# A change to a kernel

A Trainium2 kernel in Tile. Each change is traced through the code before it is run; then its result is given, and at the end why.

## The inputs

From the reference program:

~~~python
D_MODEL = 2048
BATCH = 1
SEQ = 256
DEPTH = 1
POOL_WINDOWS = (2, 4, 8, 16)
POOL_GROUPS = 4
POOL_WIDTH = D_MODEL // 2
POOL_GROUP_DIM = POOL_WIDTH // POOL_GROUPS
GLA_HEADS = 4
GLA_KEY_DIM = D_MODEL // 2
GLA_VALUE_DIM = D_MODEL
GLA_HEAD_K = GLA_KEY_DIM // GLA_HEADS
GLA_HEAD_V = GLA_VALUE_DIM // GLA_HEADS
GLA_GATE_RANK = 16
GLA_GATE_TAU = 16.0
GLA_CHUNK = 64
D_FF = -(-8 * D_MODEL // (3 * 256)) * 256
N_BRANCHES = 2
EPS = 1e-6
IN_SIZES = (POOL_WIDTH, GLA_KEY_DIM, GLA_KEY_DIM, GLA_VALUE_DIM, GLA_GATE_RANK, GLA_VALUE_DIM, N_BRANCHES * D_MODEL)
D_IN = sum(IN_SIZES)
DEPTH_2 = 2
MEM_TOKENS = 256
ROPE_THETA = 10000.0
Q_BLOCK = 128
MLA_HEADS = D_MODEL // 256
QK_NOPE_DIM = 128
QK_ROPE_DIM = 64
QK_HEAD_DIM = QK_NOPE_DIM + QK_ROPE_DIM
V_HEAD_DIM = 128
Q_LORA_RANK = D_MODEL // 4
KV_LORA_RANK = D_MODEL // 8
MLA_WIDTH = MLA_HEADS * V_HEAD_DIM
CONV_WIDTH = D_MODEL // 4
CONV_K = 3
MEM_HEADS = 4
MEM_HEAD_DIM = D_MODEL // 16
def setup_inputs(seed=0):
    out = dict(first_inputs(seed))
    for name, value in second_inputs(seed + 1).items():
        if name != "x":
            out[name + "_2"] = value
    return out
def setup_inputs(seed=0):
    import zlib
    import numpy as np
    out = dict(_drawn_inputs(seed))
    spreads = {}
    factors = {'b_branch_gates': 8.0,
     'q_norm_g_2': 8.0,
     'kv_norm_g_2': 8.0,
     'mem_norm_g_2': 8.0,
     'post_norm_g_2': 3.627}
    for name, (base, spread) in spreads.items():
        noise = np.random.default_rng([zlib.crc32(name.encode()), seed]).standard_normal(out[name].shape)
        drawn = base * np.exp(spread * noise) if base else spread * noise
        out[name] = __import__('jax').numpy.asarray(drawn.astype(out[name].dtype))
    for name, factor in factors.items():
        out[name] = (out[name] * factor).astype(out[name].dtype)
    return out
~~~

## The kernel

This version passes the check below. Parts that the changes do not touch are left out, as marked.

~~~python
from contextlib import ExitStack
import numpy as np
import concourse.bacc as bacc
import concourse.bass as bass
import concourse.tile as tile
from concourse import mybir
from concourse.bass_utils import run_bass_kernel_spmd
F32 = mybir.dt.float32
F32R = mybir.dt.float32r
I32 = mybir.dt.int32
U8 = mybir.dt.uint8
AF = mybir.ActivationFunctionType
ALU = mybir.AluOpType
AX = mybir.AxisListType
P = 128
T = 256
D = 2048
EPS = 1e-6
FF = 5632
FF_PARTS = ((0, 16), (16, 16), (32, 12))
LEVELS = (1, 2, 4, 8, 16, 32, 64)
MASK_COLS = 128 + 64 * len(LEVELS)
MLA_SCALE = 192.0 ** -0.5
MEM_SCALE = 128.0 ** -0.5
GATE_ORDER = (4, 5, 6, 7, 0, 1, 2, 3)
CLOSING = ("wout", "fd2", "wo0", "wo1")
LOOK = 3
WARM = 12
PA, PB, PC = 3, 3, 3
GLA_GAP = 26
MLA_GAP = 2
SPLIT_BUFS = 5
RAW_BUFS = 3
SLOTS = 64
INV_FREQ = [float.fromhex(s) for s in (
# ... lines 36 to 42 left out
    "0x1.4b96c00000000p-12 0x1.f1502a0000000p-13 0x1.74eea60000000p-13 0x1.17a8e40000000p-13"
).split()]
def two_pi_pieces(count):
    from fractions import Fraction
    two_pi = 2 * Fraction(31415926535897932384626433832795028841971693993751, 10 ** 49)
    out, rest = [], two_pi
    for _ in range(count):
# ... lines 50 to 52 left out
        while Fraction(2) ** (e + 1) <= rest:
            e += 1
        unit = Fraction(2) ** (e - 11)
        piece = (rest // unit) * unit
        out.append(float(piece))
        rest -= piece
        if rest == 0:
            break
    return out
VECS = (
    [("mix_pre", 16), ("mix_post", 16), ("ffn_pre", 16), ("ffn_post", 16), ("b_gate", 8),
     ("pool_scale", 8), ("gla", 4), ("bg0", 16), ("bg1", 16)]
    + [(f"{n}{l}", w) for l in range(2) for n, w in
       (("pre", 16), ("post", 16), ("mem", 16), ("qn", 4), ("kvn", 2), ("cw0_", 4), ("cw1_", 4), ("cw2_", 4))]
)
VOFF = {}
_o = 0
for _n, _w in VECS:
    VOFF[_n] = (_o, _w)
    _o += _w
NVEC = _o
class Group:
    def __init__(self, name, kind, kt, width, n, host):
        self.name, self.kind, self.kt, self.width, self.n, self.host = name, kind, kt, width, n, host
        self.gk = next(g for g in ((8, 6, 4, 2) if kind == "T" else (4, 2)) if kt % g == 0)
        self.sk = 2 if kind == "N" else 3 if self.gk == 6 else min(4, self.gk)
        self.ng = kt // self.gk
def plan():
    g = []
    def T_(name, kt, n, host):
        g.append(Group(name, "T", kt, 256, n, host))
    def N_(name, kt, width, n, host):
        g.append(Group(name, "N", kt, width, n, host))
    win = lambda i: i["w_in"][0]
    gv = lambda i: np.concatenate([win(i)[:, 5120:5136], win(i)[:, 3072:5120]], axis=1)
    cut = lambda w, o, n: [w[:, o + 256 * c:o + 256 * c + 256] for c in range(n)]
    qk = lambda pair: (lambda i: [win(i)[:, o + 256 * h:o + 256 * h + 256] for h in (2 * pair, 2 * pair + 1) for o in (2048, 1024)])
    N_("gv0", 16, 416, 1, lambda i: [gv(i)[:, :416]])
    T_("qk0", 16, 4, qk(0))
# ... lines 92 to 127 left out
MIXED = ("conv", "conv", "conv", "uqr", "conv", "att", "conv", "att", "conv", "att", "qm", "att", "qm")
def granules():
# ... lines 130 to 132 left out
    def add(g, c):
        for q in range(g.ng):
            out.append(("w_" + g.name, c * g.ng + q, [(g, c, q * g.gk, g.gk, 0)]))
    def bundle(array, row, parts):
        off, items = 0, []
        for g, c in parts:
            items.append((g, c, 0, g.kt, off))
            off += g.kt * g.width
        out.append((array, row, items))
    for g in groups:
        base, l = g.name[:-1], g.name[-1]
        if base == "conv":
            count = {}
            for b in MIXED:
                c = count[b] = count.get(b, -1) + 1
                if b == "att":
                    bundle("w_att" + l, c, [(by_name[n + l], c) for n in ("uqn", "ukn", "ukv")])
                else:
                    add(by_name[b + l], c)
        elif g.name == "wpool":
            bundle("w_wpool", 0, [(g, c) for c in range(4)])
        elif base not in ("uqr", "qm", "uqn", "ukn", "ukv"):
            for c in range(MIXED.count("gate") if base == "gate" else 0, g.n):
                add(g, c)
    return out
def pack(group, inputs):
    out = []
    for w in group.host(inputs):
        w = w.reshape(group.ng, group.gk, P, group.width)
        out.append(w.transpose(0, 2, 1, 3).reshape(group.ng, P, group.gk * group.width))
    return np.concatenate(out, axis=0)
def host_arrays(inputs):
# ... lines 165 to 170 left out
    col = lambda v: v.reshape(-1, P).T
    src = {"mix_pre": f["norm_mix_pre"][0], "mix_post": f["norm_mix_post"][0], "ffn_pre": f["norm_ffn_pre"][0],
           "ffn_post": f["norm_ffn_post"][0], "b_gate": f["b_gate"][0], "pool_scale": f["pool_scale"][0],
           "gla": f["gla_norm"][0], "bg0": f["b_branch_gates"][0, 0], "bg1": f["b_branch_gates"][0, 1]}
    for l in range(2):
        src.update({f"pre{l}": f["pre_norm_g_2"][l], f"post{l}": f["post_norm_g_2"][l], f"mem{l}": f["mem_norm_g_2"][l],
                    f"qn{l}": f["q_norm_g_2"][l], f"kvn{l}": f["kv_norm_g_2"][l]})
        for j in range(3):
            src[f"cw{j}_{l}"] = f["conv_w_2"][l, j]
    arrays["vecs"] = np.ascontiguousarray(np.concatenate([col(src[n]) for n, _ in VECS], axis=1))
    fm = lambda a: np.ascontiguousarray(a[0].reshape(T, 8, 2, P).transpose(1, 3, 2, 0).reshape(8, P, 2 * T))
    arrays["xT"] = fm(f["x"])
    arrays["memT"] = fm(f["mem_2"])
    arrays["wgu"] = np.ascontiguousarray(f["w_gate_up"][0])
    arrays["pos"] = np.ascontiguousarray(f["positions_2"][0].reshape(2, P).T)
    arrays["c_ident"] = np.eye(P, dtype=np.float32)
    j, i = np.arange(P)[:, None], np.arange(P)[None, :]
    masks = [j == i]
    for s in LEVELS:
        up = np.arange(64) // s * 2 * s + s + np.arange(64) % s
        masks.append((j // (2 * s) == up[None] // (2 * s)) & (j // s % 2 == 0))
    arrays["c_masks"] = np.ascontiguousarray(np.concatenate(masks, axis=1).astype(np.float32))
    t = np.arange(T) + 1
    cnt = np.stack([1.0 / np.minimum(t, w) for w in (2, 4, 8, 16)]).astype(np.float32)
    arrays["c_count"] = np.ascontiguousarray(np.broadcast_to(cnt[:, None, None, :], (4, P, 2, T)).reshape(4, P, 2 * T))
    arrays["c_freq"] = np.ascontiguousarray(np.broadcast_to(np.array(INV_FREQ, np.float32)[None], (P, 32)))
    return arrays
def strided(ap, offset, dims):
    return bass.AP(tensor=ap.tensor, offset=ap.offset + offset, ap=[list(ap.ap[0])] + [list(d) for d in dims])
def v2(t):
    return t.rearrange("p (a t) -> p a t", t=T)
class Act:
    def __init__(self, k, name, n):
        self.t = [k.new(f"{name}{s}", F32R) for s in range(n)]
        self.ready = set()
    def both(self, kt):
        return self.t[kt]
    def hi(self, kt):
        return self.t[kt][:, :T]
    def lo(self, kt):
        return self.t[kt][:, T:]
class Kernel:
    def __init__(self, ctx, tc, ins, out):
        self.tc, self.nc, self.ins, self.out = tc, tc.nc, ins, out
        pool = lambda name, bufs, **kw: ctx.enter_context(tc.tile_pool(name=name, bufs=bufs, **kw))
        self.cp = pool("const", 1)
        self.sp = pool("small", 2)
        self.raw = pool("raw", RAW_BUFS)
        self.spl = pool("split", SPLIT_BUFS)
        self.slots = pool("slots", SLOTS)
        self.pm = pool("pmain", 2, space=bass.MemoryType.PSUM)
# ... lines 222 to 225 left out
    def _n(self, name):
        self.uid += 1
        return f"{name}_{self.uid}"
    def new(self, name, dt=F32):
        return self.slots.tile([P, 2 * T], dt, tag="slot", name=self._n(name))
    def aux(self, name="aux"):
        return self.pa.tile([P, 2, T], F32, tag="aux", name=self._n(name))
    def small(self, shape, tag, bufs=4, dt=F32):
        return self.sp.tile(shape, dt, tag=tag, bufs=bufs, name=self._n(tag))
    def vec(self, name, i):
        o = VOFF[name][0]
        return self.vecs[:, o + i:o + i + 1]
    def vecb(self, name, i, n):
        o = VOFF[name][0]
        return self.vecs[:, o + i:o + i + n].unsqueeze(2).to_broadcast([P, n, T])
    @staticmethod
    def tok(ap, n=2):
        return ap.unsqueeze(1).to_broadcast([P, n, T])
    def start(self, gen):
        self.gens.append(gen)
    def advance(self):
        for g in list(self.gens):
            try:
                next(g)
            except StopIteration:
                self.gens.remove(g)
    def need(self, key):
        n = 0
        while key not in self.S:
            n += 1
            assert n < 10000, key
            self.advance()
        return self.S[key]
    def wait(self, key):
        while key not in self.S:
            yield
        return self.S[key]
    def pause(self, n):
        for _ in range(n):
            yield
    def staggered(self, gens, gap):
        active, pending, n = [], list(gens), 0
        while active or pending:
            if pending and n % gap == 0:
                active.append(pending.pop(0))
            n += 1
            for g in list(active):
                try:
                    next(g)
                except StopIteration:
                    active.remove(g)
            yield
    def split(self, act, kt, src, scale=1.0):
        nc = self.nc
        nc.scalar.mul(act.hi(kt), src, scale)
        nc.vector.scalar_tensor_tensor(act.lo(kt), src, scale, act.hi(kt).bitcast(F32), ALU.mult, ALU.subtract)
        act.ready.add(kt)
    def rstd(self, acc, dim, key, urgent=False):
        nc = self.nc
        n = 2
        if not urgent:
            nc.vector.tensor_add(acc[:, :T], acc[:, :T], acc[:, T:2 * T])
            n = 1
            yield from self.pause(2)
        ps = self.aux("st")
        pv = ps[:, 0, 0:2]
        for i in range(2):
            for q in range(n):
                nc.tensor.matmul(pv[:, i:i + 1], acc[:, q * T + i * P:q * T + (i + 1) * P], self.ones[:, 0:1],
                                 start=(i == 0 and q == 0), stop=(q == n - 1), skip_group_check=True)
        ms = self.small([P, 2], "ms")
        nc.vector.tensor_scalar(ms, pv, 1.0 / dim, EPS, ALU.mult, ALU.add)
        rs = self.small([P, 2], "rs_" + key, 1)
        nc.gpsimd.tensor_tensor(rs, ms, self.mhalf, op=ALU.pow)
        dg = self.small([P, 2, P], "diag", 1)
        for i in range(2):
            nc.vector.tensor_scalar(dg[:, i], self.ident, rs[:, i:i + 1], None, ALU.mult)
        yield
        if not urgent:
            yield
        pb = self.aux("rb")
        nc.tensor.matmul(pb[:, 0], self.ones, dg.rearrange("p a b -> p (a b)"), start=True, stop=True)
        if urgent:
            return rs, pb[:, 0]
        rb = self.small([P, T], "rb_" + key, 1)
        nc.scalar.copy(rb, pb[:, 0])
        return rs, rb
    def build_stream(self):
        self.units = []
        self.granules = granules()
        self.loaded = {}
        made = {}
        for gi, (_, _, items) in enumerate(self.granules):
            for g, c, k0, n, off in items:
                ch = made.setdefault((g.name, c), {"g": g, "c": c, "ps": None})
                for k in range(0, n, g.sk):
                    at, m = off + k * g.width, g.sk * g.width
                    u = self.units[-1] if self.units else None
                    if u is None or u["gran"] != gi or u["m"] + m > 1024:
                        u = {"gran": gi, "off": at, "m": 0, "subs": [], "lastg": False}
                        self.units.append(u)
                    u["subs"].append({"ch": ch, "unit": u, "off": u["m"], "kt": k0 + k, "n": g.sk, "last": k0 + k + g.sk >= g.kt})
                    u["m"] += m
            self.units[-1]["lastg"] = True
    def load(self, gi, parts=1):
        if gi >= len(self.granules):
            return
        array, row, items = self.granules[gi]
        t = self.loaded[gi] = self.raw.tile([P, 2048], F32, tag="raw", name=self._n("raw"))
        g, _, _, n, off = items[-1]
        m = (off + n * g.width) // parts
        for q in range(parts):
            self.nc.sync.dma_start(t[:, q * m:(q + 1) * m], self.ins[array][row][:, q * m:(q + 1) * m])
    def do_split(self, i):
        u = self.units[i]
        m = u["m"]
        raw = self.loaded[u["gran"]][:, u["off"]:u["off"] + m]
        wh = u["wh"] = self.spl.tile([P, 1024], F32R, tag="wh", name=self._n("wh"))
        wl = u["wl"] = self.spl.tile([P, 1024], F32R, tag="wl", name=self._n("wl"))
        self.nc.scalar.copy(wh[:, :m], raw)
        self.nc.vector.tensor_sub(wl[:, :m], raw, wh[:, :m].bitcast(F32))
        if u["lastg"]:
            self.load(u["gran"] + RAW_BUFS)
    def do_mm(self, s):
        ch = s["ch"]
        g, c = ch["g"], ch["c"]
        mm = self.nc.tensor.matmul
        w = g.width
        if ch["ps"] is None:
            if g.kt < 8 and g.width == 256:
                ch["ps"] = self.aux("short")
            elif g.name in CLOSING and c == 7:
                ch["ps"] = [self.aux("close") for _ in range(2)]
            else:
                ch["ps"] = self.pm.tile([P, 1024], F32, tag="pm", name=self._n("pm"))
            ch["act"] = self.acts(g.name, c)
        ps, act, wh, wl = ch["ps"], ch["act"], s["unit"]["wh"], s["unit"]["wl"]
        closing = g.name in CLOSING and c == 7
        for kk in range(s["n"]):
            tries = 0
            while s["kt"] + kk not in act.ready:
                tries += 1
                assert tries < 1000, (g.name, s["kt"] + kk)
                self.advance()
        order = [(kk, j) for kk in range(s["n"]) for j in range(2)]
        if closing and s["last"]:
            order.sort(key=lambda a: a[1])
        for kk, j in order:
            kt = s["kt"] + kk
            st, en = kt == 0, kt == g.kt - 1
            o = s["off"] + kk * w
            if g.kt < 8 and w == 256:
                st, out = st and j == 0, ps[:, j]
                js = slice(j * P, (j + 1) * P)
                if g.kind == "N":
                    ops = [(act.hi(kt)[:, js], wh[:, o:o + w]), (act.hi(kt)[:, js], wl[:, o:o + w]), (act.lo(kt)[:, js], wh[:, o:o + w])]
                else:
                    h, l = wh[:, o + j * P:o + (j + 1) * P], wl[:, o + j * P:o + (j + 1) * P]
                    ops = [(h, act.hi(kt)), (h, act.lo(kt)), (l, act.hi(kt))]
# ... lines 385 to 387 left out
            if g.kind == "N":
                out = ps[:, 512 * j:512 * j + w]
                tk = slice(j * P, (j + 1) * P)
                mm(out, act.hi(kt)[:, tk], wh[:, o:o + w], start=st, stop=False)
                mm(out, act.hi(kt)[:, tk], wl[:, o:o + w], start=False, stop=False)
                mm(out, act.lo(kt)[:, tk], wh[:, o:o + w], start=False, stop=en)
                continue
            h, l = wh[:, o + j * P:o + (j + 1) * P], wl[:, o + j * P:o + (j + 1) * P]
            if closing:
                out = ps[j][:, 0]
                mm(out, h, act.hi(kt), start=st, stop=False)
                mm(out, h, act.lo(kt), start=False, stop=False)
                mm(out, l, act.hi(kt), start=False, stop=en)
            else:
                out = ps[:, 512 * j:512 * j + T]
                mm(ps[:, 512 * j:512 * j + 2 * T], h, act.both(kt), start=st, stop=en, skip_group_check=True)
                mm(out, l, act.hi(kt), start=False, stop=en, skip_group_check=True)
        if s["last"]:
            gen = getattr(self, "evac_" + g.name.rstrip("0123456789"))(g.name, c, ps)
            if gen is not None:
                self.start(gen)
            ch["ps"] = None
    def total(self, ps, rb=None, dst=None):
        nc = self.nc
        v = ps.rearrange("p (j x t) -> p j x t", x=2, t=T)
        t = v2(self.new("low"))
        nc.scalar.copy(t, v[:, :, 1])
        d = t if dst is None else dst
        nc.vector.tensor_add(d, v[:, :, 0], t)
        if rb is not None:
            nc.vector.tensor_mul(d, d, self.tok(rb))
        return d
    def run(self):
        self.build_stream()
        self.constants()
        n = len(self.units)
        self.begin()
        for i in range(n):
            if i + LOOK < n:
                self.do_split(i + LOOK)
            for s in self.units[i]["subs"]:
                self.do_mm(s)
            self.advance()
        while self.gens:
            self.advance()
    def constants(self):
        nc, cp, ins = self.nc, self.cp, self.ins
        self.ones = cp.tile([P, P], F32, name="ones")
        nc.gpsimd.memset(self.ones, 1.0)
        self.mhalf = cp.tile([P, 2], F32, name="mhalf")
        nc.gpsimd.memset(self.mhalf, -0.5)
        warm = self.small([P, 1], "warm", 1)
        nc.scalar.activation(warm, self.ones[:, 0:1], AF.Exp)
        ps = self.aux("warm")
        for _ in range(WARM):
            nc.tensor.matmul(ps[:, 0, :P], self.ones, self.ones, start=True, stop=True)
        self.vecs = cp.tile([P, NVEC], F32, name="vecs")
        xs = self.x = [self.new("x") for _ in range(8)]
        x = lambda s: nc.sync.dma_start(xs[s], ins["xT"][s])
        x(0)
        nc.sync.dma_start(self.vecs, ins["vecs"])
        self.load(0, 2)
        x(1)
        x(2)
        self.load(1)
        x(3)
        x(4)
        x(5)
        self.load(2)
        x(6)
        x(7)
        self.ident = cp.tile([P, P], F32, name="ident")
        nc.sync.dma_start(self.ident, ins["c_ident"])
        self.masks = cp.tile([P, MASK_COLS], U8, name="masks")
        for a in range(0, MASK_COLS, 288):
            mf = self.new("maskf")[:, :288]
            nc.sync.dma_start(mf, ins["c_masks"][:, a:a + 288])
            nc.gpsimd.tensor_copy(self.masks[:, a:a + 288], mf)
        self.wgu = [self.new("wgu")[:16] for _ in range(2)]
        for a in range(2):
            nc.sync.dma_start(self.wgu[a], ins["wgu"][:, 512 * a:512 * a + 512])
        self.freq = cp.tile([P, 32], F32, name="freq")
        nc.sync.dma_start(self.freq, ins["c_freq"])
        self.pos = cp.tile([P, 2], I32, name="pos")
        nc.sync.dma_start(self.pos, ins["pos"])
    def begin(self):
        nc, cp = self.nc, self.cp
        h = self.S["h_b1"] = Act(self, "h", 16)
        def pair(q):
            for kt in (2 * q, 2 * q + 1):
                self.split(h, kt, v2(self.x[kt // 2])[:, kt % 2], self.vec("mix_pre", kt))
        for q in range(LOOK):
            pair(q)
            self.do_split(q)
        def rest():
            for q in range(LOOK, 8):
                pair(q)
                yield
        self.start(rest())
        self.hbg = cp.tile([P, 32], F32, name="hbg")
        o = VOFF["bg0"][0]
        nc.vector.tensor_scalar(self.hbg, self.vecs[:, o:o + 32], 0.5, None, ALU.mult)
        self.hgla = cp.tile([P, 4], F32, name="hgla")
        o = VOFF["gla"][0]
        nc.vector.tensor_scalar(self.hgla, self.vecs[:, o:o + 4], 0.5, None, ALU.mult)
        self.start(self.stats_of(self.x, "b1", LOOK))
        self.start(self.rope_tables())
    def stats_of(self, tiles, key, delay=0):
        nc = self.nc
        eng = nc.vector if key == "b1" else nc.gpsimd
        acc = None
        yield from self.pause(delay)
        for s, t in enumerate(tiles):
            sq = self.new("sq")
            nc.scalar.activation(sq, t, AF.Square)
            if acc is None:
                acc = sq
            else:
                eng.tensor_add(acc, acc, sq)
            if s % 2:
                yield
        rs, rb = yield from self.rstd(acc, D, "h")
        self.S["rs_" + key], self.S["rb_" + key] = rs, rb
    def rope_tables(self):
        nc = self.nc
        yield from self.pause(10)
        pf = self.small([P, 2], "posf", 1)
        nc.vector.tensor_copy(pf, self.pos)
        ang = self.small([P, 2, 32], "ang", 1)
        nt = self.small([P, 2, 32], "angn", 1)
        for i in range(2):
            nc.vector.tensor_scalar(ang[:, i], self.freq, pf[:, i:i + 1], None, ALU.mult)
        magic = 12582912.0
        for e, count in ((24, 5), (12, 4), (0, 4)):
            unit = 2.0 ** e
            nc.vector.tensor_scalar(nt, ang, 1.0 / (2 * np.pi * unit), magic, ALU.mult, ALU.add)
            nc.vector.tensor_scalar(nt, nt, magic, None, ALU.subtract)
            for piece in two_pi_pieces(count):
                nc.vector.scalar_tensor_tensor(ang, nt, -piece * unit, ang, ALU.mult, ALU.add)
            yield
        nc.vector.tensor_scalar(ang, ang, 3.1415925, -3.1415925, ALU.min, ALU.max)
        sin = self.small([P, 2, 32], "sin", 1)
        cos = self.small([P, 2, 32], "cos", 1)
        nc.scalar.activation(nt, ang, AF.Abs)
        nc.scalar.activation(sin, ang, AF.Sin)
        nc.scalar.activation(cos, nt, AF.Sin, bias=float(np.pi / 2), scale=-1.0)
        self.S["rope"] = (sin, cos)
    def acts(self, name, c):
        base = name.rstrip("0123456789")
        if base in ("gv", "p", "qk", "ga", "r", "gb"):
            return self.S["h_b1"]
        if base == "wpool":
            return self.need(("d", c))
        if base in ("bra", "brb", "wout"):
            return self.need({"bra": "pool", "brb": "og", "wout": "mix"}[base])
        if base in ("mk", "mv"):
            return self.need("mem_" + name)
        if base == "fu":
            return self.need("h_ffn")
        if base == "fd":
            return self.need("f" + name[2])
        l = name[-1]
        return self.need({"lat": "h_l", "conv": "h_l", "qm": "h_l", "gate": "h_l", "uqn": "qlat", "uqr": "qlat",
                          "ukn": "kvlat", "ukv": "kvlat", "wo": "y"}[base] + l)
    def evac_gv(self, name, c, ps):
        nc = self.nc
        c += int(name[2])
        w = 400 if c == 4 else 416
        rs = yield from self.wait("rs_b1")
        lo, hi = c * 416, c * 416 + w
        if c == 0:
            self.S["v"] = {}
            gl = self.small([P, 2, 16], "glr", 1)
            for i in range(2):
                nc.scalar.mul(gl[:, i], ps[:, 512 * i:512 * i + 16], rs[:, i:i + 1])
            self.start(self.gate_rank(gl))
        for h in range(4):
# ... lines 565 to 567 left out
            for i in range(2):
                if (h, i) not in self.S["v"]:
                    self.S["v"][h, i] = self.new("v")
                nc.scalar.mul(self.S["v"][h, i][:, a - 16 - 512 * h:b - 16 - 512 * h],
                              ps[:, 512 * i + a - lo:512 * i + b - lo], rs[:, i:i + 1])
            if b == 16 + 512 * h + 512:
                self.S["v_done", h] = True
    def gate_rank(self, gl):
        nc = self.nc
        yield
        ps = self.aux("glrT")
        for i in range(2):
            nc.tensor.transpose(ps[:16, 0, i * P:(i + 1) * P], gl[:, i], self.ident)
        yield
        gT = self.cp.tile([16, T], F32, name="glrT")
        nc.scalar.copy(gT, ps[:16, 0])
        self.S["glrT"] = gT
    def evac_qk(self, name, c, ps):
        nc = self.nc
        rb = yield from self.wait("rb_b1")
        h = 2 * int(name[2]) + c // 2
        t = self.new("kq")
        if c % 2 == 0:
            self.total(ps, rb, v2(t))
            self.S["k", h] = t
        else:
            self.total(ps, None, v2(t))
            nc.vector.scalar_tensor_tensor(v2(t), v2(t), 0.0625, self.tok(rb), ALU.mult, ALU.mult)
            self.S["q", h] = t
            if h == 0:
                self.start(self.staggered([self.gla_head(a) for a in range(4)], GLA_GAP))
    def evac_p(self, name, c, ps):
        nc = self.nc
        rb = yield from self.wait("rb_b1")
        p = self.total(ps, rb)
        cnt = self.new("count")
        nc.sync.dma_start(cnt, self.ins["c_count"][c])
        bufs = [v2(self.new("win")) for _ in range(2)]
        yield
        cur = p
        for n in range(c + 1):
            dst, step = bufs[n % 2], 1 << n
            nc.vector.tensor_add(dst[:, :, step:], cur[:, :, step:], cur[:, :, :T - step])
            nc.vector.tensor_copy(dst[:, :, :step], cur[:, :, :step])
            cur = dst
            if n % 2:
# ... lines 614 to 619 left out
        for j in range(2):
            self.split(d, j, cur[:, j])
        self.S["d", c] = d
    def evac_wpool(self, name, c, ps):
        if c == 0:
            self.S["pool"] = Act(self, "pool", 8)
        for j in range(2):
            self.split(self.S["pool"], 2 * c + j, ps[:, j], self.vec("pool_scale", 2 * c + j))
    def gla_head(self, h):
        nc = self.nc
        gT = yield from self.wait("glrT")
        K = yield from self.wait(("k", h))
        Q = yield from self.wait(("q", h))
        pu = self.aux("u")
        for c in range(2):
            o = (2 * (h % 2) + c) * P
            nc.tensor.matmul(pu[:, c], self.wgu[h // 2][:, o:o + P], gT, start=(c == 0), stop=True, skip_group_check=True)
        B, F = self.new("B"), self.new("F")
        nc.gpsimd.memset(B, 0.0)
        at = self.new("at")
        nc.gpsimd.memset(at[:, :384], 0.0)
        yield
        e = self.new("e")
        for c in range(2):
            b = self.vec("b_gate", 2 * h + c)
            nc.vector.tensor_scalar(v2(F)[:, c], pu[:, c], b, 0.0, ALU.add, ALU.min)
            nc.scalar.activation(v2(e)[:, c], pu[:, c], AF.Abs, bias=b)
# ... lines 647 to 651 left out
        W, PS = {}, {}
        def prep(li):
            s = 1 << (li - 1)
            if li > 1:
                q = s // 2
                half = lambda t, o: strided(t, o, [[s, 2 * T // s], [1, q]])
                end = lambda o: strided(F, o, [[s, 2 * T // s], [0, q]])
                nc.vector.tensor_add(half(B, 0), half(B, 0), end(s - 1))
                nc.vector.tensor_add(half(F, q), half(F, q), end(q - 1))
            x, w = self.new("xd"), self.new("w")
            for src, kq, o in ((B, K, 0), (F, Q, s)):
# ... lines 663 to 666 left out
        def products(li):
# ... lines 668 to 670 left out
            for c in range(2):
# ... lines 672 to 674 left out
                for i in range(2):
                    tk = slice(i * P, (i + 1) * P)
                    o = ps[:, 0, i * P:(i + 1) * P]
                    if li:
                        a = v2(w)[:, c, tk]
                        b = strided(w, c * T + i * P + s, [[2 * s, 64 // s], [1, s]])
                        o = o[:, 0:64].rearrange("p (b s) -> p b s", s=s)
                    else:
                        a, b = v2(K)[:, c, tk], v2(Q)[:, c, tk]
                    nc.tensor.matmul(o, a, b, start=(i == 0 and c == 0), stop=(c == 1), skip_group_check=True)
        def keep(li):
            ps = PS.pop(li)
            if li == nlev - 1:
                nc.vector.tensor_copy(at[:, P:2 * P], ps[:, 0, :P])
                return
            s = 1 << max(li - 1, 0)
            dst = [[2 * s, 64 // s], [1, s]] if li else [[1, P]]
            src = [[s, 64 // s], [1, s]] if li else [[1, P]]
            m = strided(self.masks, 64 + 64 * li if li else 0, [[0, 2]] + src)
            nc.vector.copy_predicated(strided(at, s if li else 0, [[2 * P, 2]] + dst), m, strided(ps, 0, [[P, 2]] + src))
        for st in range(nlev + 3):
            if 2 <= st < nlev + 2:
# ... lines 697 to 706 left out
        o = [self.new("o") for _ in range(2)]
        acc = None
        for half in range(2):
            ps = self.aux("o")
            for a in range(2):
                vt = slice((2 * half + a) * P, (2 * half + a + 1) * P)
                nc.tensor.matmul(ps[:, a], v[0][:, vt], at[:, 0:T], start=(a == 0), stop=False, skip_group_check=True)
                nc.tensor.matmul(ps[:, a, P:], v[1][:, vt], at[:, T:T + P], start=False, stop=True, skip_group_check=True)
            yield
            sq = self.new("sq")
            nc.scalar.activation(v2(sq), ps, AF.Square)
            g = self.hgla[:, 2 * half:2 * half + 2].unsqueeze(2).to_broadcast([P, 2, T])
            nc.vector.tensor_mul(v2(o[half]), ps, g)
            if half:
                nc.vector.tensor_add(acc, acc, sq)
            else:
                acc = sq
        _, rb = yield from self.rstd(acc, 512, "o")
        for half in range(2):
            nc.vector.tensor_mul(v2(o[half]), v2(o[half]), self.tok(rb))
        self.S["o", h] = o
    def evac_bra(self, name, c, ps):
        self.S["ya", c] = self.total(ps)
    def evac_brb(self, name, c, ps):
        self.S["yb", c] = self.total(ps)
    def evac_r(self, name, c, ps):
# ... lines 733 to 739 left out
        yield
        nc.vector.scalar_tensor_tensor(t, t, 1.0, z, ALU.add, ALU.mult)
        o = yield from self.wait(("o", c // 2))
        nc.vector.tensor_mul(t, t, v2(o[c % 2]))
        yield
        for j in range(2):
            self.split(self.S["og"], 2 * c + j, t[:, j])
    def gate(self, c, ps, b):
        nc = self.nc
        z = self.total(ps, self.S["rb_b1"])
        yield
        t = v2(self.new("th"))
        for j in range(2):
            o = 16 * b + 2 * c + j
            nc.scalar.activation(t[:, j], z[:, j], AF.Tanh, scale=0.5, bias=self.hbg[:, o:o + 1])
        yield
        return t
    def evac_ga(self, name, c, ps):
        t = yield from self.gate(c, ps, 0)
        ya = self.S["ya", c]
        self.nc.vector.scalar_tensor_tensor(ya, t, 1.0, ya, ALU.add, ALU.mult)
    def evac_gb(self, name, c, ps):
        nc = self.nc
        if c == 0:
            self.S["mix"] = Act(self, "mix", 16)
        t = yield from self.gate(c, ps, 1)
        nc.vector.scalar_tensor_tensor(t, t, 1.0, self.S.pop(("yb", c)), ALU.add, ALU.mult)
        nc.vector.tensor_add(t, t, self.S.pop(("ya", c)))
        yield
        for j in range(2):
            self.split(self.S["mix"], 2 * c + j, t[:, j], 0.5)
    def post(self, c, ps, gain, nxt, add=None):
        nc = self.nc
        if c == 0:
            self.mg, self.acc = [], self.new("acc")
        m = self.new("mg")
        self.mg.append(m)
        if c < 7:
            y = self.total(ps) if ps is not None else add
            yield
            sq = v2(self.new("sq") if c else self.acc)
            nc.scalar.activation(sq, y, AF.Square)
            yield
            nc.vector.tensor_mul(v2(m), y, self.vecb(gain, 2 * c, 2))
            if c:
                nc.vector.tensor_add(v2(self.acc), v2(self.acc), sq)
            return
        ys = []
        for j in range(2):
            y = ps[j][:, 0]
            if add is not None:
                nc.vector.tensor_add(add[:, j], add[:, j], y)
                y = add[:, j]
            sq = self.new("sq")[:, :T]
            nc.scalar.activation(sq, y, AF.Square)
            nc.vector.tensor_add(self.acc[:, j * T:(j + 1) * T], self.acc[:, j * T:(j + 1) * T], sq)
            ys.append(y)
        for j in range(2):
            nc.vector.tensor_scalar(v2(m)[:, j], ys[j], self.vec(gain, 14 + j), None, ALU.mult)
        self.start(self.finish_post(nxt))
    def finish_post(self, nxt):
# ... lines 801 to 805 left out
        yield
        _, rb = yield from self.rstd(self.acc, D, "post", True)
        scale = lambda s: nc.vector.tensor_mul(v2(mg[s]), v2(mg[s]), self.tok(rb))
        if not nxt:
            scale(0)
            for s in range(8):
                if s < 7:
                    scale(s + 1)
                (nc.vector if s % 2 else nc.gpsimd).tensor_add(x[s], x[s], mg[s])
                nc.sync.dma_start(self.out[s], x[s])
            return
        kts = lambda st: (2 * st, 2 * st + 1)
        for st in range(10):
            if st < 8:
                scale(st)
                nc.gpsimd.tensor_add(x[st], x[st], mg[st])
            if 1 <= st <= 8:
                for kt in kts(st - 1):
# ... lines 824 to 831 left out
    def evac_wout(self, name, c, ps):
        if c == 0:
            self.x = [self.new("x") for _ in range(8)]
            for s in range(8):
                self.nc.sync.dma_start(self.x[s], self.ins["xT"][s])
            self.start(self.mem_prep(0, "mk0", "mv0"))
        yield from self.post(c, ps, "mix_post", ("ffn", "ffn_pre"))
    def mem_prep(self, l, *names):
        nc = self.nc
        raw = []
        def fetch():
            s = len(raw)
            if s < 8:
                raw.append(self.new("mem"))
                nc.sync.dma_start(raw[s], self.ins["memT"][s])
        for _ in range(3):
# ... lines 848 to 852 left out
        acc = None
# ... lines 854 to 870 left out
    def evac_mk(self, name, c, ps):
        rb = yield from self.wait("rb_mem")
        t = self.total(ps, rb)
        yield
        self.S[name, c] = self.heads(t)
        if c == 1:
            self.S.pop("mem_" + name)
    def heads(self, src):
        a = Act(self, "head", 2)
        for j in range(2):
            self.split(a, j, src[:, j])
        return a
    def values(self, ps, n, rs=None):
        nc = self.nc
        out = []
# ... lines 886 to 896 left out
    def evac_mv(self, name, c, ps):
        rs = yield from self.wait("rs_mem")
        self.S[name] = self.values(ps, 512, rs)
        self.S.pop("mem_" + name)
    def evac_fu(self, name, c, ps):
        nc = self.nc
        key = "f" + name[2]
        if c == 0:
            self.S[key] = Act(self, "f", FF_PARTS[int(name[2])][1])
        rb = yield from self.wait("rb_ffn")
        z = self.total(ps, rb)
        yield
# ... lines 909 to 916 left out
        part = int(name[2])
# ... lines 918 to 932 left out
    def evac_lat(self, name, c, ps):
        nc = self.nc
        l = name[-1]
        rs = yield from self.wait("rs_l" + l)
        if c == 0:
            self.ql = [self.new("ql") for _ in range(2)]
# ... lines 939 to 1036 left out
    def evac_uqn(self, name, c, ps):
        self.S["qT" + name[-1], c] = self.heads(ps)
    def evac_ukn(self, name, c, ps):
        self.S["kT" + name[-1], c] = self.heads(ps)
    def evac_uqr(self, name, c, ps):
# ... lines 1042 to 1044 left out
        parts = []
# ... lines 1046 to 1056 left out
        self.start(self.rope_qT(l, parts))
    def rope_qT(self, l, parts):
        nc = self.nc
        yield from self.pause(2)
# ... lines 1061 to 1070 left out
    def evac_ukv(self, name, c, ps):
        l = name[-1]
        self.S["vN" + l, c] = self.values(ps, 256)
        if c == 0:
            self.start(self.staggered([self.mla_head(l, h) for h in range(8)], MLA_GAP))
    def softmax_pv(self, ps, scale, v, out):
# ... lines 1077 to 1104 left out
        nc.scalar.copy(out, po[:, 0])
    def scores(self, ps, i, q, k, h, last):
        tk = slice(i * P, (i + 1) * P)
        mm = lambda a, b, st, en: self.nc.tensor.matmul(ps[:, i], a, b, start=st, stop=en, skip_group_check=True)
        mm(q.hi(h)[:, tk], k.hi(h), i == 0, False)
        mm(q.hi(h)[:, tk], k.lo(h), False, False)
        mm(q.lo(h)[:, tk], k.hi(h), False, last)
        return mm
# ... lines 1113 to 1134 left out
    def evac_qm(self, name, c, ps):
        l = name[-1]
        t = self.total(ps, self.S["rb_l" + l])
        yield
        q = self.heads(t)
        yield from self.pause(PA)
        o = v2(self.new("att"))
        yield from self.staggered([self.memory_head(l, c, h, q, o) for h in range(2)], 2)
        self.S["mixer" + l, 6 + c] = o
    def memory_head(self, l, c, h, q, o):
        ps = self.aux("sc")
        for i in range(2):
            self.scores(ps, i, q, self.S["mk" + l, c], h, True)
        yield
        a = (2 * c + h) * P
        v = [[x[:, a:a + P] for x in t] for t in self.S["mv" + l]]
        yield from self.softmax_pv(ps, MEM_SCALE, v, o[:, h])
    def evac_gate(self, name, c, ps):
# ... lines 1153 to 1162 left out
        key = ("mixer" + l, GATE_ORDER[c])
        yield from self.wait(key)
        nc.vector.tensor_mul(t, t, self.S.pop(key))
        yield
        for j in range(2):
            self.split(self.S["y" + l], 2 * c + j, t[:, j], 0.5)
    def evac_wo(self, name, c, ps):
        l = name[-1]
        if c == 0 and l == "0":
            self.start(self.mem_prep(1, "mv1"))
        yield from self.post(c, ps, "post" + l, ("l1", "pre1") if l == "0" else None)
def build(tc, ins, out):
    with ExitStack() as ctx:
        k = Kernel(ctx, tc, ins, out)
        with tc.manual_schedule():
            k.run()
def kernel(**inputs):
    arrays = host_arrays(inputs)
    nc = bacc.Bacc("TRN2", target_bir_lowering=False, num_devices=1)
    ins = {n: nc.dram_tensor(n, a.shape, mybir.dt.from_np(a.dtype), kind="ExternalInput").ap() for n, a in arrays.items()}
    out = nc.dram_tensor("outT", (8, P, 2 * T), F32, kind="ExternalOutput").ap()
    with tile.TileContext(nc) as tc:
        build(tc, ins, out)
    r = run_bass_kernel_spmd(nc, [arrays], core_ids=[0])
    y = r.results[0]["outT"]
    return np.ascontiguousarray(y.reshape(8, P, 2, T).transpose(3, 0, 2, 1).reshape(1, T, D))
~~~

## The check

Each version is built for the chip and then run in the instruction-level simulator with its race detector on. The run must end, and the outputs must be finite and agree with the reference within bounds. A version can fail by a data race, a semaphore race, a deadlock, NaN or inf, wrong values, a read of memory that it has not written, or a refusal by the build. The simulator fills memory that was never written with NaN and refuses most reads of bytes that still belong to an earlier tile. Tile gives a tile its slot at its first write; tiles of one tag take their slots in the order in which the code first writes them, while other ready work may be reordered; a deadlock over slots is found when the kernel is built.

## Change 1, to the kernel above

~~~diff
--- before.py
+++ after.py
@@ -318,13 +318,14 @@
         for gi, (_, _, items) in enumerate(self.granules):
             for g, c, k0, n, off in items:
                 ch = made.setdefault((g.name, c), {"g": g, "c": c, "ps": None})
-                for k in range(0, n, g.sk):
-                    at, m = off + k * g.width, g.sk * g.width
+                step = g.sk if gi else 1
+                for k in range(0, n, step):
+                    at, m = off + k * g.width, step * g.width
                     u = self.units[-1] if self.units else None
-                    if u is None or u["gran"] != gi or u["m"] + m > 1024:
+                    if u is None or u["gran"] != gi or u["m"] + m > (1024 if gi else 512):
                         u = {"gran": gi, "off": at, "m": 0, "subs": [], "lastg": False}
                         self.units.append(u)
-                    u["subs"].append({"ch": ch, "unit": u, "off": u["m"], "kt": k0 + k, "n": g.sk, "last": k0 + k + g.sk >= g.kt})
+                    u["subs"].append({"ch": ch, "unit": u, "off": u["m"], "kt": k0 + k, "n": step, "last": k0 + k + step >= g.kt})
                     u["m"] += m
             self.units[-1]["lastg"] = True
     def load(self, gi, parts=1):
@@ -334,8 +335,11 @@
         t = self.loaded[gi] = self.raw.tile([P, 2048], F32, tag="raw", name=self._n("raw"))
         g, _, _, n, off = items[-1]
         m = (off + n * g.width) // parts
-        for q in range(parts):
+        def piece(q):
             self.nc.sync.dma_start(t[:, q * m:(q + 1) * m], self.ins[array][row][:, q * m:(q + 1) * m])
+        if parts > 1:
+            return (piece(q) for q in range(parts))
+        piece(0)
     def do_split(self, i):
         u = self.units[i]
         m = u["m"]
@@ -442,59 +446,72 @@
         for _ in range(WARM):
             nc.tensor.matmul(ps[:, 0, :P], self.ones, self.ones, start=True, stop=True)
         self.vecs = cp.tile([P, NVEC], F32, name="vecs")
+        dma = nc.sync.dma_start
+        vecs = lambda a, b: dma(self.vecs[:, a:b], ins["vecs"][:, a:b])
         xs = self.x = [self.new("x") for _ in range(8)]
-        x = lambda s: nc.sync.dma_start(xs[s], ins["xT"][s])
-        x(0)
-        nc.sync.dma_start(self.vecs, ins["vecs"])
-        self.load(0, 2)
+        x = lambda s: dma(xs[s], ins["xT"][s])
+        half = lambda s, j: dma(xs[s][:, j * T:(j + 1) * T], ins["xT"][s][:, j * T:(j + 1) * T])
+        half(0, 0)
+        vecs(0, 16)
+        w = self.load(0, 4)
+        next(w)
+        half(0, 1)
+        next(w)
         x(1)
+        next(w)
+        next(w)
         x(2)
         self.load(1)
         x(3)
         x(4)
-        x(5)
         self.load(2)
-        x(6)
-        x(7)
+        for q in range(5, 8):
+            x(q)
+        vecs(16, NVEC)
         self.ident = cp.tile([P, P], F32, name="ident")
-        nc.sync.dma_start(self.ident, ins["c_ident"])
+        dma(self.ident, ins["c_ident"])
+    def more_constants(self):
+        nc, cp, ins = self.nc, self.cp, self.ins
+        dma = nc.sync.dma_start
+        self.wgu = [self.new("wgu")[:16] for _ in range(2)]
+        for a in range(2):
+            dma(self.wgu[a], ins["wgu"][:, 512 * a:512 * a + 512])
+        self.freq = cp.tile([P, 32], F32, name="freq")
+        dma(self.freq, ins["c_freq"])
+        self.pos = cp.tile([P, 2], I32, name="pos")
+        dma(self.pos, ins["pos"])
         self.masks = cp.tile([P, MASK_COLS], U8, name="masks")
+        yield from self.pause(4)
+        o = VOFF["bg0"][0]
+        self.hbg = cp.tile([P, 32], F32, name="hbg")
+        nc.vector.tensor_scalar(self.hbg, self.vecs[:, o:o + 32], 0.5, None, ALU.mult)
+        o = VOFF["gla"][0]
+        self.hgla = cp.tile([P, 4], F32, name="hgla")
+        nc.vector.tensor_scalar(self.hgla, self.vecs[:, o:o + 4], 0.5, None, ALU.mult)
         for a in range(0, MASK_COLS, 288):
             mf = self.new("maskf")[:, :288]
-            nc.sync.dma_start(mf, ins["c_masks"][:, a:a + 288])
+            dma(mf, ins["c_masks"][:, a:a + 288])
             nc.gpsimd.tensor_copy(self.masks[:, a:a + 288], mf)
-        self.wgu = [self.new("wgu")[:16] for _ in range(2)]
-        for a in range(2):
-            nc.sync.dma_start(self.wgu[a], ins["wgu"][:, 512 * a:512 * a + 512])
-        self.freq = cp.tile([P, 32], F32, name="freq")
-        nc.sync.dma_start(self.freq, ins["c_freq"])
-        self.pos = cp.tile([P, 2], I32, name="pos")
-        nc.sync.dma_start(self.pos, ins["pos"])
+            yield from self.pause(4)
     def begin(self):
         nc, cp = self.nc, self.cp
         h = self.S["h_b1"] = Act(self, "h", 16)
-        def pair(q):
-            for kt in (2 * q, 2 * q + 1):
-                self.split(h, kt, v2(self.x[kt // 2])[:, kt % 2], self.vec("mix_pre", kt))
+        def part(kt):
+            self.split(h, kt, v2(self.x[kt // 2])[:, kt % 2], self.vec("mix_pre", kt))
         for q in range(LOOK):
-            pair(q)
+            part(q)
             self.do_split(q)
         def rest():
-            for q in range(LOOK, 8):
-                pair(q)
-                yield
+            for kt in range(LOOK, 16):
+                part(kt)
+                if kt % 2:
+                    yield
         self.start(rest())
-        self.hbg = cp.tile([P, 32], F32, name="hbg")
-        o = VOFF["bg0"][0]
-        nc.vector.tensor_scalar(self.hbg, self.vecs[:, o:o + 32], 0.5, None, ALU.mult)
-        self.hgla = cp.tile([P, 4], F32, name="hgla")
-        o = VOFF["gla"][0]
-        nc.vector.tensor_scalar(self.hgla, self.vecs[:, o:o + 4], 0.5, None, ALU.mult)
-        self.start(self.stats_of(self.x, "b1", LOOK))
+        self.start(self.stats_of(self.x, "b1", 2))
+        self.start(self.more_constants())
         self.start(self.rope_tables())
     def stats_of(self, tiles, key, delay=0):
         nc = self.nc
-        eng = nc.vector if key == "b1" else nc.gpsimd
         acc = None
         yield from self.pause(delay)
         for s, t in enumerate(tiles):
@@ -503,14 +520,14 @@
             if acc is None:
                 acc = sq
             else:
-                eng.tensor_add(acc, acc, sq)
-            if s % 2:
+                nc.gpsimd.tensor_add(acc, acc, sq)
+            if s % 2 or key == "b1":
                 yield
         rs, rb = yield from self.rstd(acc, D, "h")
         self.S["rs_" + key], self.S["rb_" + key] = rs, rb
     def rope_tables(self):
         nc = self.nc
-        yield from self.pause(10)
+        yield from self.pause(60)
         pf = self.small([P, 2], "posf", 1)
         nc.vector.tensor_copy(pf, self.pos)
         ang = self.small([P, 2, 32], "ang", 1)
~~~

### Trace

1. Hunks in order.
- `build_stream`: granule 0 is cut in steps of one k-tile, with units of at most 512 columns (tags `wh`, `wl`).
- `load`: with `parts > 1` it returns a generator of DMA pieces instead of issuing them.
- `constants`: x tile 0 arrives in halves, `vecs` in two DMAs, granule 0 in four. Mask, wgu, freq and pos loads leave.
- `more_constants`: a new generator holding those loads plus `hbg` and `hgla`.
- `begin`: splits one k-tile at a time; stats delay becomes 2.
- `stats_of`: adds go to `nc.gpsimd`; for `b1` there is a yield on every tile.
- `rope_tables`: the pause goes from 10 to 60.

2. Granule 0 is `gv0`: kind N, kt 16, width 416, so gk = 4, sk = 2, ng = 4. Before, a sub was 832 columns, giving two units per granule and eight units for `gv0`. Now granule 0 has m = 416, and 416 + 416 = 832 > 512, so it has four units at offsets 0, 416, 832, 1248. Granules 1 to 3 keep two each, so `gv0` takes 4 + 6 = 10 units, indices 0 to 9. `last` in granule 0 is at most 3 + 1 >= 16, which is false. The indexing is right.

3. `load(0, 4)`: m = 1664 // 4 = 416. `load` itself has no `yield`, so the tile is made at the call, and four `next(w)` calls issue q = 0 to 3. All 1664 columns are written before `do_split(0)`. `load(1)` reaches `piece(0)` with m equal to the whole width. Closed.

4. Do the split buffers and raw slots hold? `begin` splits units 0, 1, 2, and `do_split(3)` at i = 0 carries `lastg` and calls `load(3)`, after every read of granule 0's tile. At most units i to i + 3 are live, four against `SPLIT_BUFS` = 5. Closed.

5. Is `h` ready in time? `begin` makes kt 0 to 2. `rest` makes kt 3 at advance 1, 4 and 5 at advance 2, 6 and 7 at advance 3, up to 15 at advance 7. Unit 3 needs kt 3 and unit 4 needs 4 and 5, after advance 4. No extra `self.advance()` runs in `do_mm`, so advance number i + 1 ends unit i.

6. Who writes the moved constants? `vecs(0, 16)` covers `mix_pre`, whose offset is 0 and width 16. `vecs(16, NVEC)` precedes every other reader. In `more_constants`, wgu, freq and pos are loaded at advance 1; `hbg`, `hgla` and mask columns 0:288 at advance 5; 288:576 at advance 9. `gla_head` starts only after `evac_qk` for q 0, whose chunk ends at unit 17 (step 7). `rope_tables` reads pos and freq after 60 yields. All names exist by then. The GpSimd adds touch SBUF only, which the engine may access. Closed.

7. When does `rs_b1` appear, measured against the `pm` pool with two buffers? The first tile of tag `pm` is `gv0`, written from unit 0, with its last matmul in unit 9. `qk0` has kt 16, width 256, gk = 8, sk = 4, so 1024 columns per sub, two units per granule, two granules per chunk: chunk 0 is units 10 to 13 and chunk 1 begins at unit 14. Those two groups are the first two printed in `plan`, and `granules` adds them by `for g in groups`. The third `pm` tile is therefore first written in `do_mm` of unit 14, and it needs the slot of `gv0`. That slot is freed by the reads in `evac_gv`, which stand behind `rs = yield from self.wait("rs_b1")`.

8. Advances of `stats_of` now: 1 and 2 are the pause; 3 to 10 square tiles 0 to 7, one each; 11 does the `tensor_add` and the first pause yield of `rstd`; 12 the second; 13 issues the `st` matmuls, `ms`, `rs`, `dg` and yields; 14 is the extra yield; 15 issues `pb`, `nc.scalar.copy(rb, pb[:, 0])` and sets `rs_b1`. Advance 15 ends unit 14, so the third tile's matmuls come first in the code.

9. The same count on the passing kernel: pause 1 to 3, tiles in pairs at 4 to 7, `rstd` at 8 and 9, matmuls at 10, yield at 11, `rs_b1` at 12. There `gv0` was units 0 to 7, `qk0` chunk 0 units 8 to 11, and the third tile unit 12. Advance 12 ends unit 11, so all reads of `gv0` preceded it. Two units were added to the stream, but three advances to the statistics, and the margin was zero.

10. Is being one advance late harmless, since `evac_gv` uses only `rs`, whose PE matmuls are issued at advance 13, before unit 14? The vector and GpSimd work for `rs` can finish. The order at advance 15 decides. `stats_of` stands before `evac_gv` in `self.gens`, so `nc.scalar.copy(rb, pb[:, 0])` precedes the `nc.scalar.mul` reads of `ps` on ScalarE. That copy needs the `pb` matmul, which follows unit 14's matmuls on TensorE. The Trainium skill's PSUM page states that the ScalarE queue is strict FIFO and that matmuls start and complete in program order.

11. The chain then closes on itself. Unit 14's matmuls wait for the slot of `gv0`; that waits for the `evac_gv` multiplications; those sit behind the copy of `rb` on ScalarE; that waits for the `pb` matmul; and that sits behind unit 14's matmuls on TensorE. In code order nothing in the cycle can move. `build` wraps the run in `tc.manual_schedule()`, which points to code order being kept. Were ready work lifted past the blocked matmuls, `pb` could go first and the cycle would open.

12. Remaining places: the `slots` pool holds 8 x, 16 h, 2 wgu and a few squares and mask tiles early on, far below 64. The diff leaves the instructions of `rstd` unchanged.

13. Weighing: the loads, indices and moved constants close. The one fault found is the third `pm` tile at unit 14, one advance before `gv0` is evacuated, with a cycle through the TensorE and ScalarE queues. It is met at build, before any value is computed. The forecast is a deadlock over the `pm` slots, with doubt remaining only over how far the scheduler may reorder under `manual_schedule`.

Verdict before the run: it deadlocks (chance of passing: 27 in 100).

### Result

The version deadlocked.

~~~text
DeadlockException: Deadlock detected!
Tile pm_92_479 (needed by I-480, InstMatmult from kernel.py::407) is waiting for a slot of tag 'pm' of pool 'pmain' (bufs=2); all of that tag's slots are held by pm_39_168, pm_77_383.
Tile raw_104_536 (needed by I-537, InstDMACopy from kernel.py::339) is waiting for a slot of tag 'raw' of pool 'raw' (bufs=3); all of that tag's slots are held by raw_76_381, raw_82_425, raw_91_477.
If the tiles on a line above must be live at the same time, raise bufs= for their tag or give some of them another tag.
  line 1201, in kernel: with tile.TileContext(nc) as tc:
~~~

## Trying a fix

Steps 7 to 11 found it. `pm_92_479` is the third `pm` tile, first written in unit 14; holders `pm_39_168` and `pm_77_383` are `gv0` and `qk0` chunk 0, unread before advance 15. The `raw_104_536` line follows from the stalled stream. One repair is to bring `rs_b1` to advance 14; shortening the new start delay keeps every other part.

~~~diff
--- before.py
+++ after.py
@@ -508,5 +508,5 @@
                     yield
         self.start(rest())
-        self.start(self.stats_of(self.x, "b1", 2))
+        self.start(self.stats_of(self.x, "b1", 1))
         self.start(self.more_constants())
         self.start(self.rope_tables())
~~~

The pause takes advance 1, the squares 2 to 9, `rstd` 10 and 11, the matmuls 12, and `rs_b1` comes at 14. `evac_gv` follows in the same advance, before unit 14. That is the passing kernel's order shifted by two units, again with no margin. Each square still follows the split of its x tile, and no tile is added. A left-out line or a second fault that the deadlock hid remains the main risk. Chance of passing: 90 in 100.

The patched version passed the check.

The run confirms that the deadlock is gone and that no second fault hid behind it; the patched version was not run on a chip. The patch cures the fault for the check and adds no wait. It gives up one advance of the start delay, and the margin is again zero. The words "to advance 14" name the latest advance that serves with the copy of `rb` on ScalarE ahead of the reads, not the only one. That the `raw` line follows from the stall is inferred. No other printed place needs mending.

## Why change 1 failed

The rule that decides the case is that a `pm` slot is held until its tile has been read, so that read must not stand behind anything that itself waits behind the matmul that first writes the tile needing the slot. Here the reads stood behind the copy of `rb`, and the copy behind the `pb` matmul. Issuing the reads before unit 14 avoids this. It comes from the message and the code. Before the change, the key was set at advance 12 and the third tile was written in unit 12. The order held with nothing to spare.

On a chip. The build stops while the instructions are being ordered, so no program exists and nothing reaches a chip.

On a chip. The build stops while the instructions are being ordered, so no program exists and nothing reaches a chip.

The trace in hindsight. The forecast was right. Steps 7, 8 and 10 decided it, and they hold. The result settles step 11's doubt, whether ready work could be "lifted past the blocked matmuls": here the `pb` matmul was not. The cycle itself is inferred, since the message prints only the slot holders, but the patched version, which only starts the statistics, and with them the key, one advance earlier, passed. Step 7's stream order leans on `plan` and `granules`, partly left out; the run bears it out. The trace named no second fault, and none showed.

To carry over. When a change alters how many units precede a tile's reuse or how many yields precede its evacuation, recount both. The order is safe when the advance that issues the last read of the evacuation comes before the unit that first writes the tile needing that slot, provided those reads do not themselves wait for another slot that is freed only behind that unit's first matmul. If it comes later, check that nothing the evacuation waits for, on its own engine or another, stands behind that unit's first matmul.
